# A change to a kernel

A Trainium2 kernel in raw Bass. Each change is traced through the code before it is run; then its result is given, and at the end why.

## The inputs

From the reference program:

~~~python
D_MODEL = 1024
BATCH = 1
SEQ = 256
DEPTH = 1
DEC_BATCH = 1
DEC_SEQ = 32
PAST_LEN = 256
CHUNK = 64
Q_BLOCK = 128
ATT_WIDTH = D_MODEL // 2
HEAD_DIM = 64
N_HEADS = ATT_WIDTH // HEAD_DIM
IDX_HEADS = 8
IDX_DIM = 64
TOPK_MAX = 256
POOL_WIDTH = D_MODEL - ATT_WIDTH
POOL_WINDOWS = (2, 4, 8, 16)
POOL_GROUPS = 4
POOL_GROUP_WIDTH = POOL_WIDTH // POOL_GROUPS
POOL_PAST = 15
N_EXPERTS = 32
TOP_K = 4
D_FF = D_MODEL
SWIGLU_LIMIT = 7.0
SWIGLU_ALPHA = 1.702
LN_EPS = 1e-5
DEEPNORM_ALPHA = (2 * DEPTH) ** 0.25
DEEPNORM_BETA = (8 * DEPTH) ** -0.25
Q_OFF = 0
K_OFF = Q_OFF + N_HEADS * HEAD_DIM
V_OFF = K_OFF + HEAD_DIM
QI_OFF = V_OFF + HEAD_DIM
KI_OFF = QI_OFF + IDX_HEADS * IDX_DIM
WI_OFF = KI_OFF + IDX_DIM
U_OFF = WI_OFF + IDX_HEADS
IN_COLS = U_OFF + POOL_WIDTH
kernel_name = "hymba_dsa_pool_moe_deepnorm_stream"
_drawn_inputs = setup_inputs
def setup_inputs(seed: int = 0) -> dict:
    key = jax.random.key(seed)
    ks = jax.random.split(key, 24)
    f32 = jnp.float32
    nrm = lambda k, shape: jax.random.normal(k, shape, f32)
    w_in = nrm(ks[7], (DEPTH, D_MODEL, IN_COLS)) * D_MODEL ** -0.5
    w_in = w_in.at[:, :, V_OFF:QI_OFF].multiply(DEEPNORM_BETA)
    return {
        'x_prompt': nrm(ks[0], (BATCH, SEQ, D_MODEL)),
        'x_sample': nrm(ks[1], (DEC_BATCH, DEC_SEQ, D_MODEL)),
        'cache_k': nrm(ks[2], (DEPTH, DEC_BATCH, PAST_LEN, HEAD_DIM)),
        'cache_v': nrm(ks[3], (DEPTH, DEC_BATCH, PAST_LEN, HEAD_DIM)),
        'cache_kidx': nrm(ks[4], (DEPTH, DEC_BATCH, PAST_LEN, IDX_DIM)),
        'state_pool': nrm(ks[5], (DEPTH, DEC_BATCH, POOL_PAST, POOL_WIDTH)),
        'ln0_g': 1.0 + 0.02 * nrm(ks[6], (D_MODEL,)),
        'ln0_b': 0.02 * nrm(ks[8], (D_MODEL,)),
        'w_in': w_in,
        'w_o': nrm(ks[9], (DEPTH, D_MODEL, D_MODEL)) * (D_MODEL ** -0.5) * DEEPNORM_BETA,
        'pool_w': nrm(ks[10], (DEPTH, POOL_GROUPS, POOL_GROUP_WIDTH, POOL_GROUP_WIDTH)) * POOL_GROUP_WIDTH ** -0.5,
        'pool_scale': 1.0 + 0.02 * nrm(ks[11], (DEPTH, POOL_WIDTH)),
        'ln1_g': 1.0 + 0.02 * nrm(ks[12], (DEPTH, D_MODEL)),
        'ln1_b': 0.02 * nrm(ks[13], (DEPTH, D_MODEL)),
        'w_router': nrm(ks[14], (DEPTH, D_MODEL, N_EXPERTS)) * D_MODEL ** -0.5,
        'b_router': 0.01 * nrm(ks[15], (DEPTH, N_EXPERTS)),
        'w1': nrm(ks[16], (DEPTH, N_EXPERTS, D_MODEL, 2 * D_FF)) * D_MODEL ** -0.5,
        'b1': 0.01 * nrm(ks[17], (DEPTH, N_EXPERTS, 2 * D_FF)),
        'w2': nrm(ks[18], (DEPTH, N_EXPERTS, D_FF, D_MODEL)) * (D_FF ** -0.5) * DEEPNORM_BETA,
        'b2': 0.01 * nrm(ks[19], (DEPTH, N_EXPERTS, D_MODEL)),
        'ln2_g': 1.0 + 0.02 * nrm(ks[20], (DEPTH, D_MODEL)),
        'ln2_b': 0.02 * nrm(ks[21], (DEPTH, D_MODEL)),
    }
def setup_inputs(seed=0):
    import zlib
    import numpy as np
    out = dict(_drawn_inputs(seed))
    spreads = {}
    factors = {'pool_scale': 3.45,
     'b_router': 3.426,
     'b1': 8.0,
     'b2': 8.0,
     'ln2_g': 2.946,
     'ln2_b': 2.749}
    for name, (base, spread) in spreads.items():
        noise = np.random.default_rng([zlib.crc32(name.encode()), seed]).standard_normal(out[name].shape)
        drawn = base * np.exp(spread * noise) if base else spread * noise
        out[name] = __import__('jax').numpy.asarray(drawn.astype(out[name].dtype))
    for name, factor in factors.items():
        out[name] = (out[name] * factor).astype(out[name].dtype)
    return out
~~~

## The kernel

This version passes the check below. Parts that the changes do not touch are left out, as marked.

~~~python
from contextlib import ExitStack
import concourse.bass as bass
from concourse import mybir
F32 = mybir.dt.float32
F32R = mybir.dt.float32r
BF16 = mybir.dt.bfloat16
I32 = mybir.dt.int32
ALU = mybir.AluOpType
ACT = mybir.ActivationFunctionType
AX = mybir.AxisListType.X
P = 128
CHUNK = 64
HEAD_DIM = 64
N_HEADS = 8
POOL_PAST = 15
# ... lines 16 to 18 left out
SWIGLU_ALPHA = 1.702
LN_EPS = 1e-5
RESIDUAL = 2.0 ** 0.25
HIDDEN_KEY = -1.0e30
TAKEN = -3.0e38
ROUND = 8388608.0
BLK = 64
def encoder_kernel(nc, ins, outs):
    (x_prompt, x_sample, cache_k, cache_v, cache_kidx, state_pool, ln0_g, ln0_b, w_in, w_o, pool_w,
     pool_scale, ln1_g, ln1_b, w_router, b_router, w1, b1, w2, b2, ln2_g, ln2_b) = ins
    (y_prompt, y_sample, k_prompt, v_prompt, kidx_prompt, pool_prompt,
     k_sample, v_sample, kidx_sample, pool_sample) = outs
    S, D = x_prompt.shape[1:]
    TS = x_sample.shape[1]
    PAST = cache_k.shape[2]
    NE = w_router.shape[2]
    F = w2.shape[2]
    IN = w_in.shape[2]
    KT = D // P
    TOK = S + TS
    NT = 3
    TOKP = NT * P
    tiles = [(0, P, P), (P, P, 2 * P), (S, TS, PAST + TS)]
    topk = [min(256, S // 4)] * 2 + [min(256, (PAST + TS) // 4)]
    assert (S, TS, D, F, PAST, KT) == (2 * P, 32, 1024, 1024, 2 * P, 8)
    K_OFF = N_HEADS * HEAD_DIM
    QI_OFF = K_OFF + 2 * HEAD_DIM
    KI_OFF = QI_OFF + N_HEADS * HEAD_DIM
    U_OFF = KI_OFF + HEAD_DIM + N_HEADS
    KW = HEAD_DIM + N_HEADS
    LAST_BLK = -(-TOK // BLK)
    MAXM = TOK * TOP_K // BLK + 2
# ... lines 51 to 57 stand in the diff
        def sb(name, shape, dt=F32):
            return ctx.enter_context(nc.sbuf_tensor(name, shape, dt))
        def sem(name):
            return ctx.enter_context(nc.semaphore(name))
        store = sb("store", [P, NSLOT * SLOT + KT * IN])
        area = store[:, 2 * SLOT:2 * SLOT + KT * IN]
        REST = 2 * SLOT + KT * IN
        def ring(s, n=1):
            at = s * SLOT if s < 2 else REST + (s - 2) * SLOT
            return store[:, at:at + n * SLOT]
        extra = store[:, REST - SLOT:REST]
        extra_pair = store[:, REST - SLOT:REST + SLOT]
        rows = sb("rows", [P, NT, D])
# ... lines 71 to 75 left out
        y_sb = sb("y_sb", [P, D], F32R)
# ... lines 77 to 79 left out
        before = sb("before", [P, P], BF16)
# ... lines 81 to 85 left out
        ln0T = sb("ln0T", [P, 2, KT])
# ... lines 87 to 97 left out
        chosen_b = sb("chosen_b", [P, NT, NE], BF16)
        gate_b = sb("gate_b", [P, 3, NT, NE + 1], BF16)
        kv_flat = kv_rows[:, :, :].rearrange("p t n -> p (t n)")
        gate_w, place = (kv_flat[:, i * NT * (NE + 1):(i + 1) * NT * (NE + 1)].rearrange("p (t e) -> p t e", t=NT)
# ... lines 102 to 105 left out
        w_o_sb = area[:, 0:KT * D].rearrange("p (k n) -> p k n", k=KT)
        sums_a = extra[:, 0:4 * UW].rearrange("p (g n) -> p g n", g=4)
        sums_b = extra[:, 4 * UW:8 * UW].rearrange("p (g n) -> p g n", g=4)
        bias_parts = area[0:3 * NE, KT * D:KT * D + 3 * F // 2].bitcast(BF16)
        assert KT * D + 3 * F // 2 <= KT * IN - SLOT
        GX = KT * BLK + NT * BLK
# ... lines 112 to 115 left out
        chosen = flat[:, (4 * NT + 3) * NE:(5 * NT + 3) * NE].rearrange("p (t e) -> p t e", t=NT)
# ... lines 117 to 122 left out
        attT = carve(late, 4 * TOK).rearrange("p (k t) -> p k t", k=4)
        lnb = carve(late, 2 * D).rearrange("p (i n) -> p i n", i=2)
        assert used[0] >= SLOT
        tokT = carve(late, KT * TOK).rearrange("p (k t) -> p k t", k=KT)
        w_router_sb = carve(late, KT * NE).rearrange("p (k n) -> p k n", k=KT)
# ... lines 128 to 133 left out
        qiT = carve(spare, 4 * TOK).rearrange("p (i t) -> p i t", i=4)
        kiT2 = carve(spare, S + PAST + TS)
        kvT = carve(spare, TOK)
        kwT = carve(spare, TOK)
# ... lines 138 to 145 left out
        qT = carve(spare, 4 * TOK).rearrange("p (i t) -> p i t", i=4)
        kT2 = carve(spare, S + PAST + TS)
# ... lines 148 to 150 left out
        diffT = carve(spare, 4 * TOK).rearrange("p (g t) -> p g t", g=4)
# ... lines 152 to 156 left out
        xT = carve(area, KT * BLK).rearrange("p (k s) -> p k s", k=KT)
# ... lines 158 to 164 left out
        rows_b = carve(area, NT * 3 * D // 2).bitcast(BF16).rearrange("p (t a n) -> p t a n", t=NT, a=3)
        assert used[0] <= KT * D
# ... lines 167 to 170 left out
        last_y = ring(1)[:, TOKP:TOKP + D // 2]
        ln2 = ring(0)[:, 0:2 * D].rearrange("p (i n) -> p i n", i=2)
        ps = ctx.enter_context(nc.psum_tensor("ps", [P, 8, 512], F32))
        ps_gu = ps[:, 0:2, :]
        ps_x = ps[:, 2, :].rearrange("p (k s) -> p k s", k=KT)
# ... lines 176 to 193 left out
        tokT_sb_v = sem("tokT_sb_v")
# ... lines 195 to 209 left out
        rows_out = sem("rows_out")
# ... lines 211 to 215 left out
        tokT_ps = sem("tokT_ps")
# ... lines 217 to 269 left out
        xT_ready = sem("xT_ready")
# ... lines 271 to 310 left out
        w2_whole = w2[0].rearrange("e (p q) n -> e p (q n)", q=KT)
# ... lines 312 to 320 left out
        for a, b in chunks:
            w_in_sb.append(area[:, at:at + KT * (b - a)].rearrange("p (j n) -> p j n", j=KT))
            at += KT * (b - a)
        assert KT * U_OFF >= KT * D
# ... lines 325 to 339 left out
        def _(sp):
            for t in range(2):
                sp.dma_start(rows[:, t, :], x_views[0][:, t, :]).then_inc(x_in[t], 16)
            sp.wait_ge(zero_rows, 1)
            sp.dma_start(rows[0:TS, 2, :], x_views[1]).then_inc(x_in[2], 16)
            sp.dma_start(ln0T[:, 0, :], ln0_g.rearrange("(p j) -> p j", j=KT)).then_inc(ln0T_in, 16)
            sp.dma_start(ln0T[:, 1, :], ln0_b.rearrange("(p j) -> p j", j=KT)).then_inc(ln0T_in, 16)
            w_in_v = w_in[0].rearrange("(p j) n -> p j n", j=KT)
            for i, (a, b) in enumerate(chunks):
                if i == 1:
                    for part in range(3):
                        r = slice(part * NE, (part + 1) * NE)
# ... lines 352 to 368 left out
            sp.dma_start(w_router_sb[:, :, :], w_router[0].rearrange("(p j) n -> p j n", j=KT)).then_inc(small_in, 16)
# ... lines 370 to 376 left out
            for t in range(2):
                for off, dram in ((0, k_prompt), (HEAD_DIM, v_prompt), (P, kidx_prompt)):
                    sp.dma_start(dram[0, 0, t * P:(t + 1) * P, :],
                                 kv_rows[:, t, off:off + HEAD_DIM]).then_inc(rows_out, 16)
            for off, dram in ((0, k_sample), (HEAD_DIM, v_sample), (P, kidx_sample)):
                sp.dma_start(dram[0, 0], kv_rows[0:TS, 2, off:off + HEAD_DIM]).then_inc(rows_out, 16)
            sp.wait_ge(proj_ps, 10)
            sp.dma_start(w_o_sb, w_o[0].rearrange("(k p) n -> p k n", p=P)).then_inc(w_o_in, 16)
# ... lines 385 to 388 left out
            sp.dma_start(pool_prompt[0, 0], last_u[0:POOL_PAST, :]).then_inc(rows_out, 16)
            sp.dma_start(pool_sample[0, 0], last_u[TS:TS + POOL_PAST, :]).then_inc(rows_out, 16)
# ... lines 391 to 398 left out
            sp.wait_ge(rows_out, 16 * 11)
# ... lines 400 to 417 left out
            def fetch(dst, src, ready):
                sp.dma_start(dst, src.rearrange("e p n -> p (e n)")).then_inc(ready, 16)
# ... lines 420 to 474 left out
            with sp.Fori(0, WIDE_PAIR) as i:
                in_order_of_release(i)
            in_order_of_use(WIDE_PAIR, False, third=False)
            with sp.Fori(WIDE_PAIR + 1, end_wide) as i:
# ... lines 479 to 485 left out
            sp.dma_start(y_prompt[0, P:2 * P, :], rows[:, 1, :]).then_inc(final_out, 16)
        @block.gpsimd
        def _(pool):
            nc.gpsimd.memset(rows[:, 2, :], 0.0).then_inc(zero_rows, 1)
# ... lines 490 to 501 left out
            nc.gpsimd.tensor_tensor(same_exp[:, 0:NE], ident[0:3 * NE, 0:NE], ident[0:3 * NE, NE:2 * NE],
                                    ALU.add).then_inc(same0, 1)
            pool.wait_ge(same0, 1)
            nc.gpsimd.tensor_tensor(same_exp[:, 0:NE], same_exp[:, 0:NE], ident[0:3 * NE, 2 * NE:3 * NE],
                                    ALU.add).then_inc(const_ready, 1)
# ... lines 507 to 520 left out
            src, dst, step = uext, sums_a, 0
            for level in range(4):
                back = 1 << level
                a = 2 * back - 1
                nc.gpsimd.tensor_tensor(dst[:, level:4, a:UW], src[:, level:4, a:UW],
                                        src[:, level:4, a - back:UW - back], ALU.add).then_inc(pool_step, 1)
                step += 1
                pool.wait_ge(pool_step, step)
                src, dst = dst, (sums_b if dst is sums_a else sums_a)
# ... lines 530 to 532 left out
            with pool.Fori(WIDE_PAIR + 1, last_wide(pool)) as i:
                for second, half, first, count, p in (
# ... lines 535 to 537 left out
                    pool.sem_inc(half, 16)
# ... lines 539 to 541 left out
                    pool.sem_inc(first[1], 16)
            pool.wait_ge(scaled, 1)
            nc.gpsimd.tensor_tensor(rows[:, 0, :], rows[:, 0, :], ln2[:, 1, :], ALU.add).then_inc(result[0], 1)
        @block.tensor
        def _(pe):
            mm = nc.tensor.matmul
            tr = nc.tensor.transpose
            def rows_to_tokT(ready):
                for t, (t0, n, _) in enumerate(tiles):
                    if t >= 1:
                        keep_warm(3)
# ... lines 553 to 559 stand in the diff
                    if t == 2:
                        last.then_inc(ready, 1)
            def keep_warm(n, bank=7):
                for _ in range(n):
                    mm(ps[:, bank, 0:P], ident[:, :], ident[:, :], start=True, stop=True)
            pe.wait_ge(ident_ready, 1)
            keep_warm(12)
            rows_to_tokT(tokT_ps)
            def project(i):
                c0, w = order[i]
                chunk = chunk_of[i]
                c0 -= chunks[chunk][0]
                pe.wait_ge(w_in_in[chunk], 16)
                if i == 0:
                    pe.wait_ge(tokT_sb_v, 4)
# ... lines 575 to 577 left out
                for j in range(KT):
                    last = mm(ps[0:w, proj_bank(i), 0:TOK], w_in_sb[chunk][:, j, c0:c0 + w], tokT[:, j, :],
                              start=(j == 0), stop=(j == KT - 1))
                last.then_inc(proj_ps, 1)
            keep_warm(12)
            def turn_heads():
                pe.wait_ge(proj_sb, 1)
                for t, (t0, n, _) in enumerate(tiles):
                    last = tr(ps[0:n, 7, t * KW:(t + 1) * KW], kwT[0:KW, t0:t0 + n], ident[0:KW, 0:KW])
                last.then_inc(kvrow_ps, 1)
            def turn_kv():
                pe.wait_ge(proj_sb, 6)
                pe.wait_ge(kvrow_sb, 2)
                for t, (t0, n, _) in enumerate(tiles):
                    last = tr(ps[0:n, 7, t * P:(t + 1) * P], kvT[:, t0:t0 + n], ident[:, :])
# ... lines 593 to 599 left out
            def index_logits(i):
                t, pair = scored[i]
                t0, n, nk = tiles[t]
                k0 = 0 if t < 2 else S
# ... lines 604 to 608 left out
                for half in range(2):
                    r = slice(half * HEAD_DIM, (half + 1) * HEAD_DIM)
                    last = mm(ps[0:n, 2 * (i % 2) + half, 0:nk], qiT[r, pair, t0:t0 + n],
# ... lines 612 to 632 left out
            def logits_of(t):
                t0, n, nk = tiles[t]
                k0 = 0 if t < 2 else S
                for h in range(N_HEADS):
# ... lines 637 to 642 left out
                    mm(qk_bank(h)[0:n, 0:nk], qT[r, h // 2, t0:t0 + n], kT2[r, k0:k0 + nk],
                       start=True, stop=True).then_inc(qk_ps, 1)
            pe_groups = [0]
            def attend(t):
                t0, n, nk = tiles[t]
# ... lines 648 to 663 left out
                keep_warm(2, bank=2)
                pe.wait_ge(probsT_sb, pe_groups[0])
                for c in range(nl):
                    lw = min(P, nk - c * P)
                    if t < 2:
                        v = kv_rows[0:lw, c, HEAD_DIM:P]
                    else:
                        v = cache_vr[0:lw, c, :] if c < 2 else kv_rows[0:lw, 2, HEAD_DIM:P]
                    pT = probsT[0:lw, c * N_HEADS * n:(c + 1) * N_HEADS * n].rearrange("p (k r n) -> p k r n", r=2, n=n)
                    for odd in range(2):
                        last = mm(ps[odd * HEAD_DIM:(odd + 1) * HEAD_DIM, 3, 0:4 * n].rearrange("p (k n) -> p k n", n=n),
                                  v, pT[:, :, odd, :], start=(c == 0), stop=(c == nl - 1))
# ... lines 676 to 686 stand in the diff
            logits_of(0)
            project(10)
            project(11)
            attend(0)
            logits_of(1)
            project(12)
            project(13)
            pe.wait_ge(state_in, 16)
            pe.wait_ge(proj_sb, 13)
            for g in range(4):
# ... lines 697 to 703 left out
            for part, at in ((0, U_S - POOL_PAST), (1, UW - POOL_PAST)):
                for g in range(4):
                    last = tr(ps[0:POOL_PAST, 4 + part, g * P:(g + 1) * P], uext[:, g, at:at + POOL_PAST],
# ... lines 707 to 716 left out
            for g in range(4):
                if g >= 2:
                    pe.wait_ge(poolT_sb, g - 1)
                mm(ps[:, 4 + g % 2, 0:TOK], pool_w_sb[:, g, :], diffT[:, g, :],
# ... lines 721 to 727 left out
            def rows_to_ps(t, banks):
                _, n, _ = tiles[t]
                pe.wait_ge(ln_done, NT + t + 1)
                for j in range(KT):
                    dst = ps[:, banks[j // 4], (j % 4) * P:(j % 4) * P + n] if t < 2 \
                        else ps[:, banks[0], j * n:(j + 1) * n]
                    last = tr(dst, rows[0:n, t, j:D:KT], ident[0:n, 0:n])
# ... lines 735 to 738 left out
            def route(t, copies):
                t0, n, _ = tiles[t]
                pe.wait_ge(h1T_sb, copies)
                for j in range(KT):
                    last = mm(ps[0:n, t // 2, t * NE:(t + 1) * NE], tokT[:, j, t0:t0 + n], w_router_sb[:, j, :],
                              start=(j == 0), stop=(j == KT - 1))
                return last
            rows_to_ps(0, (6, 7))
            mix(2, pool_ks, True, False)
            pe.wait_ge(att_ready, 3)
            mix(2, att_ks, False, True)
            route(0, 2)
# ... lines 751 to 757 stand in the diff
            pe.wait_ge(gates_ready, 1)
            for t in range(2):
                for u in range(t + 1):
                    last = mm(ps[:, 4, t * NE:(t + 1) * NE], ones_b[:, :] if u < t else before[:, :],
                              chosen_b[:, u, :], start=(u == 0), stop=(u == t))
            last.then_inc(prefix_ps, 1)
            route(2, 5).then_inc(router_ps, 1)
            keep_warm(3)
            pe.wait_ge(pick_first, 1)
            def gather_first(t, stop):
                for g in range(2):
                    last = mm(ps[g * BLK:(g + 1) * BLK, 2, :], pick0[:, t, 0, :], rows[:, t, g * 512:(g + 1) * 512],
# ... lines 770 to 774 left out
            for u in range(NT):
                mm(ps[:, 5, 0:NE], before[:, :] if u == 2 else ones_b[:, :], chosen_b[:, u, :],
                   start=(u == 0), stop=(u == 2))
            for u in range(NT):
                total = mm(ps[:, 5, NE:2 * NE], ones_b[:, :], chosen_b[:, u, :],
                           start=(u == 0), stop=(u == 2))
            total.then_inc(prefix_ps, 1)
            keep_warm(4)
            pe.wait_ge(pick_ready, 1)
            gather_first(2, True).then_inc(x_first, 1)
            keep_warm(2)
            def gather_rows(one, ready, want, done, e):
                pe.wait_ge(ready, want)
                for t in range(NT):
                    for part in range(3):
                        for g in range(2):
                            last = mm(ps[g * BLK:(g + 1) * BLK, 2, :], one[:, t, 0, :],
                                      rows_b[:, t, part, g * 512:(g + 1) * 512],
                                      start=(t == 0 and part == 0), stop=(t == NT - 1 and part == 2))
                last.then_inc(done, 1)
            def turn_x(ready, want, done):
                pe.wait_ge(ready, want)
                for c in range(4):
                    last = tr(ps[:, 2, c * P:(c + 1) * P], gx[:, c:512:4], ident[:, :])
                last.then_inc(done, 1)
            def half_of(w, c, g):
                return w[:, c * F:(c + 1) * F].rearrange("p (m g q) -> p m g q", g=2, q=4)[:, :, g, :]
            def up_products(x, e, i, odd):
                for c in range(2):
                    for g in range(2):
# ... lines 805 to 810 stand in the diff
                        pe.wait_ge(w_in_extra, 16 * (i + 1))
                    elif k == 6 and not odd:
                        pe.wait_ge(w_in_slot[3], 16 * (i + 1))
                    elif k in (4, 6):
                        pe.wait_ge(w_in_slot[2], 16 * (e + 1))
                    w = w1_halves[odd][k // 4][:, k % 4]
                    for c in range(2):
                        for g in range(2):
                            last = mm(ps_gu[g * BLK:(g + 1) * BLK, c, :], x[:, spot(k), :], half_of(w, c, g),
                                      start=False, stop=(k == KT - 1))
                    if k in (1, 3):
# ... lines 822 to 833 left out
            def down_products(e, h, free):
                if h == 0:
                    for g in range(2):
                        a = 2 * F + g * 512
                        mm(ps_y[g * BLK:(g + 1) * BLK, :], sel[:, :], bias_parts[:, a:a + 512],
                           start=True, stop=False)
                pe.wait_ge(w_in_slot[4 + h], 16 * (e + 1))
                for c in range(4):
                    for g in range(2):
                        last = mm(ps_y[g * BLK:(g + 1) * BLK, :], hT[:, c, h, :],
# ... lines 844 to 853 left out
            def down_half(q, h):
                pe.wait_ge(half_hT, q + 1)
                for c in (2 * q, 2 * q + 1):
                    for g in range(2):
                        last = mm(ps_y[g * BLK:(g + 1) * BLK, :], hT[:, c, h, :],
# ... lines 859 to 861 left out
            def turn_pick(src, dst, gates_of, done):
                for t in range(NT):
                    mm(dst[:, t * P:(t + 1) * P], src[:, t].rearrange("p h s -> p (h s)"), ident_b[:, :],
                       start=True, stop=True)
                for t in range(NT):
                    last = mm(dst[:, TOKP:TOKP + 3], src[:, t].rearrange("p h s -> p (h s)"),
                              gate_b[:, :, t, gates_of], start=(t == 0), stop=(t == NT - 1))
                last.then_inc(done, 1)
            def combine(t, done, dst=ps_c):
                for g in range(2):
                    last = mm(dst[:, g, :], giveT[:, t * P:(t + 1) * P], y_sb[:, g * 512:(g + 1) * 512],
                              start=True, stop=True)
                last.then_inc(done, 1)
            end_wide = last_wide(pe)
            turn_x(x_first_sb, 1, x_gathered)
            pe.wait_ge(pass_cols_ready, 1)
# ... lines 878 to 887 stand in the diff
                    pe.wait_ge(y_ready, e + 1)
                    pe.wait_ge(giveT_ready, e + 1)
                    combine(0, comb_done[0])
                    combine(2, comb_done[2], dst=ps_sum[2])
                    keep_warm(2, bank=4)
                    pe.wait_ge(last_give, 1)
                    turn_half(0)
                    keep_warm(3, bank=4)
                    for g in range(2):
                        a = 2 * F + g * 512
                        mm(ps_y[g * BLK:(g + 1) * BLK, :], sel[:, :], bias_parts[:, a:a + 512],
# ... lines 899 to 906 left out
                    combine(1, comb_done[1], dst=ps_sum[1])
# ... lines 908 to 936 left out
            def start_sum(t, e):
# ... lines 938 to 940 left out
                for g in range(2):
                    mm(ps_sum[t][0:n, g, :], ident[0:n, 0:n], rows[0:n, t, g * 512:(g + 1) * 512],
                       start=True, stop=False)
            def add_last(t):
                n = tiles[t][1]
                for g in range(2):
                    r = slice(g * BLK, (g + 1) * BLK)
                    last = mm(ps_sum[t][0:n, g, :], last_giveT[r, t * P:t * P + n], last_y[r, :], start=False, stop=True)
# ... lines 949 to 951 left out
        def _(act):
# ... lines 953 to 958 left out
            def tokT_copies(src, done, banks, parts=range(5)):
                for i in parts:
                    act.wait_ge(src, i + 1)
                    if i < 4:
                        t, q = i // 2, i % 2
                        copy(tokT[:, 4 * q:4 * q + 4, t * P:(t + 1) * P],
                             ps[:, banks[i], :].rearrange("p (j t) -> p j t", j=4)).then_inc(done, 1)
                    else:
                        copy(tokT[:, :, S:TOK],
                             ps[:, banks[i], 0:KT * TS].rearrange("p (j t) -> p j t", j=KT)).then_inc(done, 1)
            for t, (_, n, _) in enumerate(tiles):
                sqrt_of(0, (t,))
                act.wait_ge(norm_ready, t + 1)
# ... lines 972 to 979 stand in the diff
            def take(i):
                c0, w = order[i]
                bank = ps[:, proj_bank(i), :]
                act.wait_ge(proj_ps, i + 1)
                if i in (0, 5):
                    lo, raw = (kiT2, kwT) if i == 0 else (kT2, kvT)
                    for half in range(2):
                        r = slice(half * HEAD_DIM, (half + 1) * HEAD_DIM)
                        copy(lo[r, 0:S], bank[0:HEAD_DIM, 0:S])
                        copy(lo[r, S + PAST:S + PAST + TS], bank[0:HEAD_DIM, S:TOK])
                    copy(raw[0:w, :], bank[0:w, 0:TOK]).then_inc(proj_sb, 1)
                elif i < 5:
                    copy(qiT[:, i - 1, :], bank[:, 0:TOK]).then_inc(proj_sb, 1)
                elif i < 10:
                    copy(qT[:, i - 6, :], bank[:, 0:TOK]).then_inc(proj_sb, 1)
                else:
                    g = i - 10
                    copy(uext[:, g, POOL_PAST:U_S], bank[:, 0:S])
                    copy(uext[:, g, U_S + POOL_PAST:UW], bank[:, S:TOK]).then_inc(proj_sb, 1)
            def heads_rows():
                act.wait_ge(kvrow_ps, 1)
                copy(kv_rows[:, 0:2, P:P + KW], ps[:, 7, 0:2 * KW].rearrange("p (t n) -> p t n", t=2)).then_inc(kvrow_sb, 1)
                copy(kv_rows[0:TS, 2, P:P + KW], ps[0:TS, 7, 2 * KW:3 * KW]).then_inc(kvrow_sb, 1)
            def kv_rows_copies():
                act.wait_ge(kvrow_ps, 2)
                copy(kv_rows[:, 0:2, 0:P], ps[:, 7, 0:2 * P].rearrange("p (t n) -> p t n", t=2)).then_inc(kvrow_sb, 1)
                copy(kv_rows[0:TS, 2, 0:P], ps[0:TS, 7, 2 * P:3 * P]).then_inc(kvrow_sb, 1)
            def cache_copies():
                act.wait_ge(cacheT_ps, 1)
                for half in range(2):
                    r = slice(half * HEAD_DIM, (half + 1) * HEAD_DIM)
                    copy(kT2[r, S:S + PAST], ps[0:HEAD_DIM, 7, 0:PAST])
                    last = copy(kiT2[r, S:S + PAST], ps[HEAD_DIM:P, 7, 0:PAST])
# ... lines 1013 to 1040 left out
            def exp_of(t):
                _, n, nk = tiles[t]
                act.wait_ge(max_ready, t + 1)
                for h in range(N_HEADS):
                    p = probs[0:n, h * nk:(h + 1) * nk]
                    last = nc.scalar.activation(p, p, ACT.Exp, bias=neg_max[0:n, t, h:h + 1],
# ... lines 1047 to 1061 left out
            def attended(t):
                t0, n, _ = tiles[t]
                act.wait_ge(pv_ps, t + 1)
                copy(attT[:, :, t0:t0 + n],
# ... lines 1066 to 1082 left out
            copy(last_u[TS:TS + POOL_PAST, :], ps[0:POOL_PAST, 5, :]).then_inc(lastu_sb, 1)
# ... lines 1084 to 1094 left out
            def gated_high(done):
                for g in range(2):
                    r = slice(g * BLK, (g + 1) * BLK)
                    nc.scalar.activation(y_sb[0:BLK, g * 512:(g + 1) * 512], ps_y[r, :], ACT.Copy,
                                         scale=gcol[r, :]).then_inc(done, 1)
# ... lines 1100 to 1102 left out
            copy(xT, ps_x).then_inc(xT_ready, 1)
# ... lines 1104 to 1106 left out
            for t in range(NT):
                copy(rows_b[:, t, 0, :], rows[:, t, :]).then_inc(part_high, 1)
# ... lines 1109 to 1112 left out
            def expert(e, last=False):
                if last:
# ... lines 1115 to 1119 left out
                    for q in range(2):
                        act.wait_ge(half_gate, q + 1)
                        nc.scalar.activation(quads(sig_sb, q), quads(g_sb, q), ACT.Sigmoid,
                                             scale=SWIGLU_ALPHA).then_inc(half_sig, 1)
# ... lines 1124 to 1130 left out
                    nc.scalar.activation(last_y[0:BLK, :], ps_y[0:BLK, :], ACT.Copy, scale=gcol[0:BLK, :]).then_inc(y_act, 1)
                    return
                act.wait_ge(gate_ready, e + 1)
                nc.scalar.activation(sig_sb, g_sb, ACT.Sigmoid, scale=SWIGLU_ALPHA).then_inc(sig_ready, 1)
# ... lines 1135 to 1141 left out
                copy(xT, ps_x).then_inc(xT_ready, 1)
# ... lines 1143 to 1156 left out
            nc.scalar.activation(rows[:, 0, :], rows[:, 0, :], ACT.Copy, scale=rstd[:, 0:1]).then_inc(scaled, 1)
# ... lines 1158 to 1160 left out
            nc.scalar.activation(ps_sum[1], rows[:, 1, :].rearrange("p (g n) -> p g n", g=2), ACT.Copy,
                                 scale=rstd[:, 1:2]).then_inc(scaled, 1)
            sqrt_of(2 * NT, (2,))
            act.wait_ge(result[0], 1)
            act.dma_start(y_prompt[0, 0:P, :], rows[:, 0, :]).then_inc(final_out, 16)
            act.wait_ge(result[2], 1)
            act.dma_start(y_sample[0], rows[0:TS, 2, :]).then_inc(final_out, 16)
            act.wait_ge(final_out, 48)
        @block.vector
        def _(dve):
            v = nc.vector
            step = [0]
            def link(ins):
                step[0] += 1
                ins.then_inc(dve_step, 1)
                dve.wait_ge(dve_step, step[0])
            def layer_norm(t, n, src, base):
                for q in range(2):
                    ins = v.bn_stats(stats[0:n, t, q, :], src[:, q * 512:(q + 1) * 512])
                link(ins)
                link(v.bn_aggr(moments[0:n, t, :], stats[0:n, t, :, :]))
                v.tensor_scalar(veps[0:n, t:t + 1], moments[0:n, t, 1:2], LN_EPS, None, ALU.add).then_inc(var_ready, 1)
                link(v.scalar_tensor_tensor(src, src, moments[0:n, t, 0:1], lnb[0:n, 0, :], ALU.subtract, ALU.mult))
                dve.wait_ge(std_ready, base + t + 1)
                link(v.reciprocal(rstd[0:n, t:t + 1], std[0:n, t:t + 1]))
                v.scalar_tensor_tensor(src, src, rstd[0:n, t:t + 1], lnb[0:n, 1, :], ALU.mult, ALU.add)\
                    .then_inc(ln_done, 1)
            def variance(t, n, src):
                for q in range(2):
                    ins = v.bn_stats(stats[0:n, t, q, :], src[:, q * 512:(q + 1) * 512])
                link(ins)
                link(v.bn_aggr(moments[0:n, t, :], stats[0:n, t, :, :]))
                v.tensor_scalar(veps[0:n, t:t + 1], moments[0:n, t, 1:2], LN_EPS, None, ALU.add).then_inc(var_ready, 1)
            def factors(t, n, base):
                dve.wait_ge(std_ready, base + t + 1)
                link(v.reciprocal(rstd[0:n, t:t + 1], std[0:n, t:t + 1]))
                v.scalar_tensor_tensor(shift[0:n, t:t + 1], moments[0:n, t, 0:1], -1.0, rstd[0:n, t:t + 1],
                                       ALU.mult, ALU.mult).then_inc(norm_ready, 1)
            for t, (_, n, _) in enumerate(tiles):
                dve.wait_ge(x_in[t], 16)
# ... lines 1201 to 1213 stand in the diff
            link(ins)
            link(v.reciprocal(rcount[:, :, :], rcount[:, :, :]))
            dve.wait_ge(bias_in, 6 * 16)
            for part in (1, 2):
                r = slice(0, (3 - part) * NE)
                link(v.tensor_copy(bias_round[r, :], bias_f[r, :]))
                ins = v.tensor_tensor(bias_f[r, :], bias_f[r, :], bias_round[r, :], ALU.subtract)
                if part == 1:
                    link(ins)
            ins.then_inc(bias_left, 1)
            dve.wait_ge(kvrow_sb, 2)
            for t, (_, n, _) in enumerate(tiles):
                ins = v.tensor_scalar(w_idx[0:n, t, :], kv_rows[0:n, t, P + HEAD_DIM:P + KW],
                                      N_HEADS ** -0.5 * HEAD_DIM ** -0.5, None, ALU.mult)
            link(ins)
            def index_scores(i):
# ... lines 1230 to 1233 left out
                for half in range(2):
                    r, w = relu_sb[0:n, i % 2, half, 0:nk], w_idx[0:n, t, 2 * pair + half:2 * pair + half + 1]
                    if pair == 0 and half == 0:
                        link(v.tensor_scalar(sc, r, w, None, ALU.mult))
                    elif half == 0:
                        link(v.scalar_tensor_tensor(sc, r, w, sc, ALU.mult, ALU.add))
                    else:
                        v.scalar_tensor_tensor(sc, r, w, sc, ALU.mult, ALU.add).then_inc(idx_used, 1)
# ... lines 1242 to 1245 left out
            def scale_rows(t):
# ... lines 1247 to 1249 left out
                dve.wait_ge(tokT_ps, 5)
                link(v.tensor_tensor(rows[0:n, t, :], rows[0:n, t, :], lnb[0:n, 0, :], ALU.mult))
                v.tensor_tensor(rows[0:n, t, :], rows[0:n, t, :], lnb[0:n, 1, :], ALU.add).then_inc(ln_done, 1)
            def keep_top(t, between=()):
# ... lines 1254 to 1261 left out
                link(v.tensor_scalar(sc, sc, TAKEN / 2, HIDDEN_KEY, ALU.is_gt, ALU.mult))
            def mask_logits(t):
# ... lines 1264 to 1266 left out
                for h in range(N_HEADS):
                    dve.wait_ge(qk_ps, N_HEADS * t + h + 1)
                    v.tensor_tensor_reduce(
                        out=probs[0:n, h * nk:(h + 1) * nk], in0=qk_bank(h)[0:n, 0:nk],
                        in1=score[0:n, t, 0:nk], scale=HEAD_DIM ** -0.5, scalar=TAKEN, op0=ALU.add, op1=ALU.max,
                        accum_out=row_max[0:n, t, h:h + 1]).then_inc(qk_used, 1)
                dve.wait_ge(qk_used, N_HEADS * (t + 1))
                v.tensor_scalar(neg_max[0:n, t, :], row_max[0:n, t, :], -1.0, None, ALU.mult).then_inc(max_ready, 1)
            def scale_probs(t, hg):
# ... lines 1276 to 1279 left out
                for h in hs:
                    p = probs[0:n, h * nk:(h + 1) * nk]
                    last = v.tensor_scalar(p, p, row_inv[0:n, t, h:h + 1], None, ALU.mult)
# ... lines 1283 to 1301 left out
            for g, w in enumerate(WINDOWS):
                s = sums_a if g % 2 == 0 else sums_b
                link(v.tensor_tensor(s[:, g, POOL_PAST:POOL_PAST + 16], s[:, g, POOL_PAST:POOL_PAST + 16],
                                     rcount[:, g, :], ALU.mult))
                v.tensor_tensor(diffT[:, g, 0:16], s[:, g, POOL_PAST:POOL_PAST + 16],
                                uext[:, g, POOL_PAST:POOL_PAST + 16], ALU.subtract)
                v.scalar_tensor_tensor(diffT[:, g, 16:S], s[:, g, POOL_PAST + 16:U_S], 1.0 / w,
                                       uext[:, g, POOL_PAST + 16:U_S], ALU.mult, ALU.subtract)
                ins = v.scalar_tensor_tensor(diffT[:, g, S:TOK], s[:, g, U_S + POOL_PAST:UW], 1.0 / w,
                                             uext[:, g, U_S + POOL_PAST:UW], ALU.mult, ALU.subtract)
            ins.then_inc(pool_diff, 1)
            for hg in range(2):
                scale_probs(2, hg)
            for g in range(4):
                dve.wait_ge(poolmm_ps, g + 1)
                v.tensor_scalar(tokT[:, 4 + g, :], ps[:, 4 + g % 2, 0:TOK], pool_scale_sb[:, g:g + 1], None,
                                ALU.mult).then_inc(poolT_sb, 1)
            def ln1(t):
                _, n, _ = tiles[t]
                dve.wait_ge(wo_ps, t + 1)
                if t < 2:
                    link(v.scalar_tensor_tensor(rows[:, t, :].rearrange("p (h n) -> p h n", h=2),
# ... lines 1324 to 1346 stand in the diff
                at = ps[0:n, ts[0] // 2, ts[0] * NE:(ts[-1] + 1) * NE].rearrange("p (t e) -> p t e", t=len(ts))
                link(v.tensor_tensor(logits[0:n, tl, :], at,
                                     b_router_sb[0:n, :].unsqueeze(1).broadcast_to([n, len(ts), NE]), ALU.add))
                for t in ts:
                    ins = v.max(top8[:, t, :], logits[:, t, :])
                link(ins)
                v.tensor_tensor(shifted[:, tl, :], logits[:, tl, :],
                                top8[:, tl, 0:1].broadcast_to([P, len(ts), NE]), ALU.subtract).then_inc(top_ready, 1)
                link(v.memset(top8[:, tl, TOP_K:8], -TAKEN))
                for t in ts:
                    ins = v.match_replace(kept[:, t, :], top8[:, t, :], logits[:, t, :], TAKEN)
                link(ins)
                v.tensor_scalar(chosen_b[0:n, tl, :], kept[0:n, tl, :], TAKEN, None, ALU.is_equal)\
                    .then_inc(gates_ready, 1)
                link(v.tensor_scalar(chosen[0:n, tl, :], kept[0:n, tl, :], TAKEN, None, ALU.is_equal))
            def put(tl, n_tl, earlier):
                link(v.scalar_tensor_tensor(place[:, tl, 0:NE], earlier.rearrange("p (t e) -> p t e", t=n_tl), 1.0,
                                            chosen[:, tl, :], ALU.add, ALU.mult))
                link(v.tensor_scalar(place[:, tl, 0:NE], place[:, tl, 0:NE], -1.0, None, ALU.add))
            first_slots = iota_slot[:, 0:BLK]
            def one_hot(dst, at, slots, n_tiles=NT):
                return v.tensor_tensor(dst,
# ... lines 1369 to 1376 left out
            one_hot(pick0[:, 0:2], place[:, 0:2, 0:1], first_slots, 2).then_inc(pick_first, 1)
            choose((2,), TS)
# ... lines 1379 to 1381 left out
            one_hot(pick0[:, 2:3], place[:, 2:3, 0:1], first_slots, 1).then_inc(pick_ready, 1)
# ... lines 1383 to 1385 left out
            for b in range(2, LAST_BLK):
                link(v.scalar_tensor_tensor(n_more, count, float(b * BLK), n_more, ALU.is_gt, ALU.add))
            link(v.tensor_tensor_scan(incl, n_more, n_more, 0.0, ALU.add, ALU.bypass))
            half = earlier_of[0:1, 0:1]
            link(v.tensor_scalar(half, incl[0:1, NE - 1:NE], 0.5, 0.25, ALU.mult, ALU.add))
            link(v.tensor_scalar(half, half, ROUND, None, ALU.add))
            dve.wait_ge(const_ready, 8)
            link(v.tensor_scalar(passes[:, 2 * MAXP:2 * MAXP + 1], half, float(NE // 2 - 2) - ROUND, None, ALU.add))
# ... lines 1394 to 1396 left out
            v.tensor_reduce(pass_cols[:, 0:1], begun, AX, ALU.add)
            link(v.tensor_tensor(n_more[:, 0:NE - 1], n_more[:, 0:NE - 1], begun, ALU.mult))
            link(v.tensor_reduce(pass_cols[:, 1:2], n_more[:, 0:NE - 1], AX, ALU.add))
            link(v.tensor_scalar(pass_cols[:, 1:2], pass_cols[:, 1:2], pass_no[:, :], -float(BLK), ALU.subtract, ALU.mult))
            v.tensor_scalar(pass_cols[:, 1:2], pass_cols[:, 1:2], float(BLK), None, ALU.add).then_inc(pass_cols_ready, 1)
            dve.wait_ge(top_exp, 1)
            link(v.tensor_tensor(weighed[:, :, :], expo[:, :, :], chosen[:, :, :], ALU.mult))
            link(v.tensor_reduce(top_s[:, :], weighed[:, :, :], AX, ALU.add))
            link(v.tensor_scalar(top_s[:, :], top_s[:, :], 1.0, None, ALU.max))
            link(v.reciprocal(top_r[:, :], top_s[:, :]))
            v.tensor_tensor(gate_w[:, :, 0:NE], weighed[:, :, :],
                            top_r[:, :].unsqueeze(2).broadcast_to([P, NT, NE]), ALU.mult).then_inc(gates_ready, 1)
            dve.wait_ge(gates_ready, 3)
            link(v.tensor_copy(pick, pick0))
            link(v.tensor_copy(gate_b[:, 0], gate_w[:, :, :]))
            link(v.tensor_tensor(gate_w[:, :, :], gate_w[:, :, :], gate_b[:, 0], ALU.subtract))
            link(v.tensor_copy(gate_b[:, 1], gate_w[:, :, :]))
            v.tensor_tensor(gate_b[:, 2], gate_w[:, :, :], gate_b[:, 1], ALU.subtract).then_inc(gate_split, 1)
            v.tensor_scalar(giveT[:, :], rows[:, 0, 0:TOKP], 0.0, None, ALU.mult).then_inc(giveT_ready, 1)
            v.tensor_scalar(y_sb[:, :], rows[:, 0, :], 0.0, None, ALU.mult).then_inc(y_ready, 1)
            def take_high(t):
                dve.wait_ge(part_high, t + 1)
                v.tensor_tensor(rest_of[t], rows[:, t, :], rows_b[:, t, 0, :], ALU.subtract).then_inc(part_rest, 1)
# ... lines 1420 to 1430 left out
            for t, (_, n, _) in enumerate(tiles):
                v.tensor_scalar(rows[0:n, t, :], rows[0:n, t, :], RESIDUAL, None, ALU.mult).then_inc(acc_init, 1)
# ... lines 1433 to 1435 left out
            def gated_low(e):
                for g in range(2):
                    r = slice(g * BLK, (g + 1) * BLK)
                    dve.wait_ge(y_high, 2 * e + 1 + g)
                    ins = v.scalar_tensor_tensor(y_sb[BLK:P, g * 512:(g + 1) * 512], ps_y[r, :], gcol[r, :],
                                                 y_sb[0:BLK, g * 512:(g + 1) * 512].bitcast(F32),
                                                 ALU.mult, ALU.subtract)
                ins.then_inc(y_ready, 1)
            def swiglu(gu, gate, sig, up, prod, want, h_out):
# ... lines 1445 to 1449 left out
                v.scalar_tensor_tensor(u_sb, u_sb, 1.0, g_sb, ALU.add, ALU.mult).then_inc(prod, 1)
                dve.wait_ge(prod, want)
                dve.wait_ge(sig, want)
                v.tensor_tensor(h_sb, u_sb, sig_sb, ALU.mult).then_inc(h_out, 1)
            def swiglu_half(q, e):
# ... lines 1455 to 1460 left out
                v.scalar_tensor_tensor(u_q, u_q, 1.0, g_q, ALU.add, ALU.mult).then_inc(half_prod, 1)
                dve.wait_ge(half_prod, q + 1)
                dve.wait_ge(half_sig, q + 1)
                v.tensor_tensor(quads(h_sb, q), u_q, quads(sig_sb, q), ALU.mult).then_inc(half_h, 1)
            def accumulate(t, comb, want, done, src=ps_c):
                _, n, _ = tiles[t]
                dve.wait_ge(comb, want)
                acc = rows[0:n, t, :].rearrange("p (h n) -> p h n", h=2)
                v.tensor_tensor(acc, acc, src[0:n, :, :], ALU.add).then_inc(done, 1)
            end = last_pass(dve)
            def expert(e, last=False):
                if not last:
# ... lines 1473 to 1475 left out
                    one_hot(pick, place[:, :, col(following)], slots).then_inc(pick_ready, 1)
                if last:
# ... lines 1478 to 1483 left out
                    v.tensor_scalar(last_y[BLK:P, :], ps_y[BLK:P, :], gcol[BLK:P, :], None, ALU.mult).then_inc(y_dve, 1)
# ... lines 1485 to 1498 left out
            def statistics(t):
                n = tiles[t][1]
                dve.wait_ge(sum_ps[t], 1)
                for q in range(2):
                    ins = v.bn_stats(stats[0:n, t, q, :], ps_sum[t][0:n, q, :])
                link(ins)
                link(v.bn_aggr(moments[0:n, t, :], stats[0:n, t, :, :]))
                v.tensor_scalar(veps[0:n, t:t + 1], moments[0:n, t, 1:2], LN_EPS, None, ALU.add).then_inc(var_ready, 1)
            def centre(t):
                n = tiles[t][1]
                v.scalar_tensor_tensor(halves(rows[0:n, t, :]), ps_sum[t][0:n], moments[0:n, t, 0:1],
                                       halves(ln2[0:n, 0, :]), ALU.subtract, ALU.mult).then_inc(centred, 1)
# ... lines 1511 to 1518 left out
            v.tensor_tensor(halves(rows[:, 1, :]), ps_sum[1], halves(ln2[:, 1, :]), ALU.add).then_inc(result[1], 1)
            centre(2)
            row = rows[0:TS, 2, :]
            dve.wait_ge(centred, 3)
            dve.wait_ge(norm_ready, NT + 3)
            v.scalar_tensor_tensor(row, row, rstd[0:TS, 2:3], ln2[0:TS, 1, :], ALU.mult, ALU.add).then_inc(result[2], 1)
# ... lines 1525 to 1528 left out
def kernel(**inputs):
# ... lines 1530 to 1534 left out
    arrays, ins, outs = {}, [], []
    for name in _INS:
        a = _np.ascontiguousarray(inputs[name])
        arrays[f"in_{name}_dram"] = a
        ins.append(nc.dram_tensor(f"in_{name}_dram", a.shape, _mybir.dt.from_np(a.dtype), kind="ExternalInput").ap())
    for i, shape in enumerate(_OUTS):
        outs.append(nc.dram_tensor(f"out_{i}_dram", shape, _mybir.dt.float32, kind="ExternalOutput").ap())
    encoder_kernel(nc, ins, outs)
    r = _run(nc, [arrays], core_ids=[0])
    return tuple(r.results[0][f"out_{i}_dram"] for i in range(len(_OUTS)))
~~~

## The check

Each version is built for the chip and then run in the instruction-level simulator with its race detector on. The run must end, and the outputs must be finite and agree with the reference within bounds. A version can fail by a data race, a semaphore race, a deadlock, NaN or inf, wrong values, a read of memory that it has not written, or a refusal by the build. The simulator fills memory that was never written with NaN and refuses most reads of bytes that still belong to an earlier tile.

## Change 1, to the kernel above

~~~diff
--- before.py
+++ after.py
@@ -51,7 +51,8 @@
     MAXP = NE + MAXM
     SLOT = 2 * 2 * F
     NSLOT = 6
-    WIDE_PAIR = 4
+    WIDE_PAIR = 6
+    MIX_W = D * TS // P
     UW = POOL_PAST + S + POOL_PAST + TS
     U_S = POOL_PAST + S
     with ExitStack() as ctx:
@@ -553,7 +554,7 @@
                     pe.wait_ge(normed, t + 1)
                     for j in range(KT):
                         last = tr(ps[:, t * 2 + j // 4 if t < 2 else 4, (j % 4) * P:(j % 4) * P + n] if t < 2 else
-                                  ps[:, 4, j * TS:(j + 1) * TS],
+                                  ps[:, 4 + j // 5, j * TS:(j + 1) * TS],
                                   rows[0:n, t, j:D:KT], ident[0:n, 0:n])
                         if t < 2 and j % 4 == 3:
                             last.then_inc(ready, 1)
@@ -676,11 +677,12 @@
                 last.then_inc(pv_ps, 1)
             def mix(t, ks, start, stop):
                 t0, n, _ = tiles[t]
+                w = 512 if t < 2 else MIX_W
                 for k in ks:
-                    for half in range(2):
-                        dst = ps[0:n, 4 * t + half, :] if t < 2 else ps[half * TS:(half + 1) * TS, 2, :]
+                    for part in range(D // w):
+                        dst = ps[0:n, 4 * t + part, :] if t < 2 else ps[part * TS:(part + 1) * TS, 2, 0:w]
                         mixed = attT if k < 4 else tokT
-                        last = mm(dst, mixed[:, k, t0:t0 + n], w_o_sb[:, k, half * 512:(half + 1) * 512],
+                        last = mm(dst, mixed[:, k, t0:t0 + n], w_o_sb[:, k, part * w:(part + 1) * w],
                                   start=(start and k == ks[0]), stop=(stop and k == ks[-1]))
                 if stop:
                     last.then_inc(wo_ps, 1)
@@ -751,7 +753,7 @@
             rows_to_ps(1, (4, 5))
             keep_warm(4)
             route(1, 4).then_inc(router_ps, 1)
-            keep_warm(4)
+            keep_warm(7)
             rows_to_ps(2, (3,))
             keep_warm(4)
             pe.wait_ge(const_ready, 8)
@@ -805,6 +807,8 @@
                         mm(ps_gu[g * BLK:(g + 1) * BLK, c, :], sel[:, :], half_of(bias_parts, c, g),
                            start=True, stop=False)
                 for k in range(KT):
+                    if k == 0:
+                        pe.wait_ge(xT_ready, e + 1)
                     if k in (0, 2):
                         pe.wait_ge((w_in_odd if odd else w_in_slot)[k // 2], 16 * (i + 1))
                     elif k == 4 and odd:
@@ -878,10 +882,8 @@
             for i in range(2):
                 last = mm(ps_pass[:, i, :], pass_cols[:, i:i + 1], ident[:, :], start=True, stop=True)
             last.then_inc(pass_rows, 1)
-            keep_warm(2)
             pe.wait_ge(bias_ready, 1)
             def expert(e, i, odd, last=False):
-                pe.wait_ge(xT_ready, e + 1)
                 pe.wait_ge(sel_ready, e + 1)
                 up_products(xT, e, i, odd)
                 if last:
@@ -972,8 +974,12 @@
                 nc.scalar.activation(rows[0:n, t, :], rows[0:n, t, :], ACT.Identity, scale=rstd[0:n, t:t + 1],
                                      bias=shift[0:n, t:t + 1]).then_inc(normed, 1)
             act.wait_ge(ln0T_in, 32)
+            act.wait_ge(tokT_ps, 4)
+            for j in range(4, KT):
+                nc.scalar.activation(tokT[:, j, P:S], ps[:, 3, (j - 4) * P:(j - 3) * P], ACT.Identity,
+                                     scale=ln0T[:, 0, j:j + 1], bias=ln0T[:, 1, j:j + 1])
             act.wait_ge(tokT_ps, 5)
-            for j in range(KT):
+            for j in range(5):
                 last = nc.scalar.activation(tokT[:, j, S:TOK], ps[:, 4, j * TS:(j + 1) * TS], ACT.Identity,
                                             scale=ln0T[:, 0, j:j + 1], bias=ln0T[:, 1, j:j + 1])
             last.then_inc(tokT_sb, 1)
@@ -1201,13 +1207,18 @@
                 variance(t, n, rows[0:n, t, :])
                 factors(t, n, 0)
             dve.wait_ge(ln0T_in, 32)
-            for i in range(4):
+            for i in range(3):
                 dve.wait_ge(tokT_ps, i + 1)
                 t, q = i // 2, i % 2
                 for j in range(4 * q, 4 * q + 4):
                     ins = v.tensor_scalar(tokT[:, j, t * P:(t + 1) * P], ps[:, i, (j % 4) * P:(j % 4 + 1) * P],
                                           ln0T[:, 0, j:j + 1], ln0T[:, 1, j:j + 1], ALU.mult, ALU.add)
                 ins.then_inc(tokT_sb_v, 1)
+            dve.wait_ge(tokT_ps, 5)
+            for j in range(5, KT):
+                ins = v.tensor_scalar(tokT[:, j, S:TOK], ps[:, 5, j * TS:(j + 1) * TS],
+                                      ln0T[:, 0, j:j + 1], ln0T[:, 1, j:j + 1], ALU.mult, ALU.add)
+            ins.then_inc(tokT_sb_v, 1)
             dve.wait_ge(const_ready, 8)
             for g, w in enumerate(WINDOWS):
                 ins = v.tensor_scalar(rcount[:, g, :], rcount[:, g, :], float(w), None, ALU.min)
@@ -1324,23 +1335,22 @@
                                                 rows[:, t, :].rearrange("p (h n) -> p h n", h=2), RESIDUAL,
                                                 ps[:, 4 * t:4 * t + 2, :], ALU.mult, ALU.add))
                 else:
-                    for half in range(2):
-                        r = rows[0:TS, 2, half * 512:(half + 1) * 512]
-                        ins = v.scalar_tensor_tensor(r, r, RESIDUAL, ps[half * TS:(half + 1) * TS, 2, :],
+                    for part in range(P // TS):
+                        r = rows[0:TS, 2, part * MIX_W:(part + 1) * MIX_W]
+                        ins = v.scalar_tensor_tensor(r, r, RESIDUAL, ps[part * TS:(part + 1) * TS, 2, 0:MIX_W],
                                                      ALU.mult, ALU.add)
-                        link(ins)
+                    link(ins)
                 layer_norm(t, n, rows[0:n, t, :], NT)
             dve.wait_ge(ln_done, NT)
             dve.wait_ge(ln_in[1], 32)
             ln1(0)
+            dve.wait_ge(rows_out, 16 * 11)
+            v.memset(chosen_b[:, 2, :], 0.0)
+            v.memset(gate_w[:, :, NE:NE + 1], 0.0)
+            link(v.memset(place[:, :, NE:NE + 1], -1.0))
             ln1(1)
             ln1(2)
-            dve.wait_ge(rows_out, 16 * 11)
-            v.memset(chosen[:, 2, :], 0.0)
-            v.memset(chosen_b[:, 2, :], 0.0)
-            ins = v.memset(gate_w[:, :, NE:NE + 1], 0.0)
-            link(ins)
-            link(v.memset(place[:, :, NE:NE + 1], -1.0))
+            link(v.memset(chosen[:, 2, :], 0.0))
             def choose(ts, n):
                 tl = slice(ts[0], ts[-1] + 1)
                 dve.wait_ge(router_ps, ts[0] // 2 + 1)
~~~

### Trace

1. The hunks in order.
 - `WIDE_PAIR` goes from 4 to 6; new `MIX_W = D * TS // P` = 1024*32/128 = 256.
 - `rows_to_tokT`: tile 2 transposes for j = 5..7 move from PSUM bank 4 to bank 5.
 - `mix`: tile 2 uses four parts of 256 columns on partitions 0, 32, 64 and 96 of bank 2.
 - `keep_warm(4)` becomes 7, in bank 7.
 - The wait on `xT_ready` moves from `expert` into `up_products`, at k == 0; one `keep_warm(2)` goes away.
 - ScalarE takes bank 3 into `tokT[:, 4:8, P:S]`, and j = 0..4 of tile 2.
 - VectorE takes banks 0..2, and j = 5..7 of tile 2 from bank 5.
 - `ln1(2)` reads four parts with one `link`. The wait on `rows_out` and three memsets move between `ln1(0)` and `ln1(1)`; the `chosen` memset stays after `ln1(2)`.

2. Start-up transposes. `tokT_ps` rises to 1 and 2 for tile 0, to 3 and 4 for tile 1, and to 5 at the last transpose of tile 2. With `4 + j // 5`, j = 0..4 gives bank 4, columns 0..159. j = 5, 6, 7 gives bank 5, columns 160..255. ScalarE reads `ps[:, 4, j * TS:...]` for `range(5)`, and VectorE reads `ps[:, 5, j * TS:...]` for `range(5, KT)`. Every column read is one that was written.

3. Could two engines meet in one bank? ScalarE reads bank 3 after count 4, while the PE writes banks 4 and 5 or warms bank 7. Bank 4 and bank 5 are read only after count 5, each by a different engine. VectorE in banks 0, 1, 2 meets nobody. The Trainium skill states a collision per bank and quadrant, and these are different banks.

4. Is all of `tokT` covered before the first projection? Columns 0:P, j 0..7 come from VectorE (i = 0, 1). Columns P:S have j 0..3 from VectorE (i = 2) and j 4..7 from ScalarE. Columns S:TOK have j 0..4 from ScalarE and 5..7 from VectorE. `tokT_sb_v` gets 3 from the loop and 1 from the new tail, which is 4, matching `pe.wait_ge(tokT_sb_v, 4)`. ScalarE's `last.then_inc(tokT_sb, 1)` is on its final activation, behind the bank 3 reads in a queue that the skill calls strict FIFO. The wait on `tokT_sb` falls in lines 575-577, left out; its value of 1 is unaltered by the change.

5. Does a new cycle arise? ScalarE issues all three `normed` increments before its wait for 4; beyond `ident_ready`, the PE needs only those to reach 5. VectorE has finished `factors` for all tiles before waiting for 5. `ln0T_in` is waited for on both engines. No cycle.

6. `mix(2)`. `D // w` = 4; part 0 writes partitions 0:32, part 3 writes 96:128, columns 0:256. M is n = 32, so each output is one column tile, and the skill lists 0/32/64/96 as output starts. The moving slice `part * w:(part + 1) * w` ends at 1024 for part 3. For tiles 0 and 1, w = 512 and there are 2 parts, as before.

7. Accumulation. Does one part's `start` clear another's bits? The skill says the cleared region is the bank times the written quadrants. Each part owns one quadrant, so the first k starts four separate groups. Between `mix(2, pool_ks, True, False)` and `mix(2, att_ks, False, True)` there is only a wait. `route(0, 2)` goes to bank 0. The groups survive.

8. Quadrants 2 and 3 of bank 2 are newly written here. Is an earlier reader still there? `attend` runs `keep_warm(2, bank=2)`, which writes all 128 partitions of that bank, so the bank was already treated as free across partitions at that point. Where `attend(2)` stands is in lines left out; no printed later reader of bank 2 exists before `ln1(2)`.

9. `ln1(2)` reads: part 3 has `rows[0:32, 2, 768:1024]` and `ps[96:128, 2, 0:256]`. One tensor input is in PSUM and one in SBUF, so the two-PSUM-input and two-SBUF-quadrant rules are not touched. The four writes are disjoint, so dropping the links between them loses no dependency. The last one is linked before `bn_stats` and sits behind the other three in VectorE's strict FIFO. `wo_ps` 3 follows the last matmul of the fourth part.

10. Moved memsets. `gate_w` and `place` are `kv_flat` columns 0:99 and 99:198, all inside tile 0 of `kv_rows`. The memset columns are 32, 65, 98 and 131, 164, 197. Readers by DMA: 6 + 3 transfers read `kv_rows`, and 2 more on `rows_out` read `last_u`, 11 in all; `dve.wait_ge(rows_out, 16 * 11)` stands ahead of the memsets.
 PE readers: `kv_rows[0:lw, c, HEAD_DIM:P]` with c = 0 is used only for t < 2; tile 2 uses `cache_vr` for c < 2 and tile 2 of `kv_rows`. Is `attend(1)` over? The printed order is `attend(0)`, `logits_of(1)`; the place of `attend(1)` is left out, but VectorE has passed `qk_ps` for tile 2 and `wo_ps` 1 by then, both of which come from later PE work if that order is kept. VectorE's own read for `w_idx` was linked long before.

11. Can the earlier `rows_out` wait deadlock? The last two transfers need `last_u`, whose copies ScalarE issues before the LayerNorm work, from PE transposes issued before the mixes. None needs `ln1(1)`. `chosen` is still set after `ln1(2)` and linked before `choose`; `chosen_b` is a tensor of its own and is ready before `choose` writes it. `step[0]` counts itself, so `dve_step` stays aligned.

12. `keep_warm(7)` writes bank 7 after `route(1, 4)`, which waited for four `h1T_sb` copies; that includes the copies out of banks 6 and 7. The next transposes go to bank 3. This closes at once.

13. Moved `xT_ready` wait. The first reader of `x` is the k = 0 product, and the wait stands just before it. Ahead of it now run the bias products into `ps_gu`, banks 0 and 1, using `sel` and `bias_parts`; `sel_ready` and `bias_ready` are still waited for first. Did `xT_ready` also guard `ps_gu` against overwriting? For a middle pass, `down_products` reads `hT`, made from `h_sb`, which VectorE writes after its reads of the gate and up banks. The PE passes that before the next expert.
 For e = 0, the router logits in banks 0 and 1 were read in `choose`, ahead of `pass_cols_ready`, which the PE waits for. The bank of `ps_pass` is left out, so its reader cannot be placed. The removed `keep_warm(2)` carried no wait.

14. `WIDE_PAIR` = 6. SP runs pairs 0..5, then pair 6, then 7 up to `end_wide`; GpSimd runs 7 up to the same bound. The bound written in `passes` is a rounded half plus `NE // 2 - 2` = 14, at least 14, so neither loop is empty and pair 6 lies inside. Both engines use the same name, and the PE's `16 * (i + 1)` counts by pair. The bodies with the credit order are partly left out; every printed use moves together.

15. No fault follows from the printed lines. The riskiest new access is the early memset of `gate_w` and `place` over `kv_rows`, closed by `dve.wait_ge(rows_out, 16 * 11)` and by tile 2 attention not reading tile 0. Next come the earlier bias products, closed by the `hT` chain. The remaining risk is in `ps_pass` and the fetch order. The forecast is that the version passes.

Verdict before the run: it passes the check (chance of passing: 80 in 100).

### Result

The version passed the check.

## Why change 1 passed

A near version failed with a data race:

~~~text
RaceCondition: Single-core race (core 0)
WRITE(store) without proper synchronization with prior op READ(store) which is PE instruction #332, but this WRITE is only synchronized with PE instructions through #320.
Prior Instruction I-1181 :  PE Matmult out=[dt.float32@ps_set+2560:[[4096, 128], [1, 512]]] in=[dt.float32@store_set+9728:[[38464, 128], [1, 512]], dt.float32@late_set+1688:[[8192, 128], [1, 128]]] start_tensor_calc=False stop_tensor_calc=False tile_size=(128, 128) tile_position=(0, 0) 
Current Instruction I-2641 : DVE Memset wait:S[rows_out]>=176 out=[dt.float32@store_set+9952:[[38464, 128], [1, 32]]] mode=Const constant=0 
~~~

From that version to this one:

~~~diff
--- before.py
+++ after.py
@@ -1346,5 +1346,4 @@
             ln1(0)
             dve.wait_ge(rows_out, 16 * 11)
-            v.memset(chosen[:, 2, :], 0.0)
             v.memset(chosen_b[:, 2, :], 0.0)
             v.memset(gate_w[:, :, NE:NE + 1], 0.0)
@@ -1352,4 +1351,5 @@
             ln1(1)
             ln1(2)
+            link(v.memset(chosen[:, 2, :], 0.0))
             def choose(ts, n):
                 tl = slice(ts[0], ts[-1] + 1)
~~~

The place that could most easily break is the group of memsets moved ahead of `ln1(1)`. One of the old group must not move: `chosen`.

`store` has 6*4096 + 8*1736 = 38464 columns per partition, as in the message, and `area` starts at 8192. The message's read at 9728 is `area` column 1536, which is `w_o_sb` k = 1, columns 512:1024. Its output at 2560 is bank 5, so it is `mix` for tile 1, part 1. The memset of 32 columns at 9952 is `area` column 1760, inside that slice at `w_o` columns 736:768.

In the near version `v.memset(chosen[:, 2, :], 0.0)` follows `ln1(0)` and the wait on `rows_out`. Those order the DMAs and the PE up to #320. The read is #332.

Here `link(v.memset(chosen[:, 2, :], 0.0))` stands after `ln1(2)`, whose `dve.wait_ge(wo_ps, t + 1)` needs 3, so every `mix` has finished reading `w_o_sb`. The memsets that did move write `chosen_b`, a tensor of its own, and `gate_w` and `place` in `kv_rows`.

The rule comes from the code and the message: a compute engine's write into a reused region must stand behind a wait that covers its last reader on every other engine.

The trace in hindsight. The forecast was right, but the closing reason was incomplete. Step 11 notes that `chosen` is "still set after `ln1(2)`" without seeing that it overlays `w_o_sb`. Step 15 then ranks `gate_w` and `place` as the riskiest access, while the near version's run shows the dangerous one was `chosen`, held by `wo_ps` reaching 3. Steps 4, 8, 10, 13 and 14 leaned on left-out lines: the `tokT_sb` wait, the place of `attend`, the bank of `ps_pass`, and the fetch bodies. For the simulator's run, the pass settles those doubts. The chip was not run.

To carry over. When initialising writes move earlier in a kernel that reuses one SBUF area, work out each target's column range separately, and check that the wait before its new place covers the last reader of every buffer overlaid there; here the wait for output DMAs did not cover the `mix` reads of `w_o_sb`.
